# Rework of the first-block modulation start-up: row sums split over GpSimd, VectorE and TensorE, with the weight preparation and parameter transpose reordered around them

A Trainium2 kernel in raw Bass, reviewed for correctness before it was run.

## The reference

~~~python
import jax, jax.numpy as jnp
from jax import lax
import numpy as np
D_MODEL = 1024
BATCH = 1
SEQ = 512
DEPTH = 1
CHUNK = 64
HEAD_DIM = 64
N_HEADS_A = 8
N_HEADS_B = 8
WIDTH_A = N_HEADS_A * HEAD_DIM
WIDTH_B = N_HEADS_B * HEAD_DIM
Q_BLOCK = 128
LEFT_CHUNKS = 8
BAND_CHUNKS = LEFT_CHUNKS + 1
BAND = BAND_CHUNKS * CHUNK
REL_CLIP = 128
N_REL = 2 * REL_CLIP + 1
D_FF = 2816
EPS = 1e-6
N_MOD = 9
FORGET_BIAS_CENTER = 3.0
NEG_INF = -1e30
IN_SIZES = (WIDTH_A, WIDTH_A, WIDTH_A, N_HEADS_A, WIDTH_B, WIDTH_B, WIDTH_B, D_MODEL, D_MODEL)
IN_COLS = sum(IN_SIZES)
kernel_name = "hybrid_fox_chunkrel_macaron_block"
def rms_norm(x, g):
    xf = x.astype(jnp.float32)
    y = xf * lax.rsqrt(jnp.mean(xf * xf, axis=-1, keepdims=True) + EPS)
    return (y * g.astype(jnp.float32)).astype(x.dtype)
def modulate(h, shift, scale):
    return h * (1.0 + scale[:, None, :]) + shift[:, None, :]
def swiglu(h, w_gate, w_up, w_down):
    return (jax.nn.silu(h @ w_gate) * (h @ w_up)) @ w_down
def forgetting_attention(q, k, v, log_f):
    B, S, H, dh = q.shape
    nb = S // Q_BLOCK
    F = jnp.cumsum(log_f, axis=1)
    F_k = F.transpose(0, 2, 1)
    q_blocks = q.reshape(B, nb, Q_BLOCK, H, dh).transpose(1, 0, 2, 3, 4)
    F_blocks = F.reshape(B, nb, Q_BLOCK, H).transpose(1, 0, 3, 2)
    starts = jnp.arange(nb, dtype=jnp.int32) * Q_BLOCK
    k_pos = jnp.arange(S, dtype=jnp.int32)
    scale = HEAD_DIM ** -0.5
    def one_block(args):
        qb, Fq, start = args
        s = jnp.einsum('bqhd,bkhd->bhqk', qb, k).astype(jnp.float32) * scale
        s = s + Fq[..., None] - F_k[:, :, None, :]
        q_pos = start + jnp.arange(Q_BLOCK, dtype=jnp.int32)
        mask = k_pos[None, :] <= q_pos[:, None]
        s = jnp.where(mask[None, None], s, NEG_INF)
        p = jax.nn.softmax(s, axis=-1).astype(v.dtype)
        return jnp.einsum('bhqk,bkhd->bqhd', p, v)
    out = lax.map(one_block, (q_blocks, F_blocks, starts))
    return out.transpose(1, 0, 2, 3, 4).reshape(B, S, H * dh)
def chunked_relpos_attention(q, k, v, rel_bias):
    B, S, H, dh = q.shape
    nc = S // CHUNK
    qc = q.reshape(B, nc, CHUNK, H, dh)
    pad = ((0, 0), (LEFT_CHUNKS, 0), (0, 0), (0, 0), (0, 0))
    kp = jnp.pad(k.reshape(B, nc, CHUNK, H, dh), pad)
    vp = jnp.pad(v.reshape(B, nc, CHUNK, H, dh), pad)
    k_band = jnp.concatenate([kp[:, j:j + nc] for j in range(BAND_CHUNKS)], axis=2)
    v_band = jnp.concatenate([vp[:, j:j + nc] for j in range(BAND_CHUNKS)], axis=2)
    s = jnp.einsum('bnqhd,bnkhd->bnhqk', qc, k_band).astype(jnp.float32) * (HEAD_DIM ** -0.5)
    qi = jnp.arange(CHUNK, dtype=jnp.int32)
    kj = jnp.arange(BAND, dtype=jnp.int32)
    dist = LEFT_CHUNKS * CHUNK + qi[:, None] - kj[None, :]
    idx = jnp.clip(dist, -REL_CLIP, REL_CLIP) + REL_CLIP
    bias = rel_bias.astype(jnp.float32)[:, idx]
    s = s + bias[None, None]
    chunk_ids = jnp.arange(nc, dtype=jnp.int32)[:, None] - LEFT_CHUNKS + jnp.arange(BAND_CHUNKS, dtype=jnp.int32)[None, :]
    key_valid = jnp.repeat(chunk_ids >= 0, CHUNK, axis=1)
    s = jnp.where(key_valid[None, :, None, None, :], s, NEG_INF)
    p = jax.nn.softmax(s, axis=-1).astype(v.dtype)
    out = jnp.einsum('bnhqk,bnkhd->bnqhd', p, v_band)
    return out.reshape(B, S, H * dh)
def token_mixing(h, w_in, forget_b, branch_gate_b, rel_bias, branch_w_a, branch_w_b, w_out):
    B, S, _ = h.shape
    proj = h @ w_in
    offs = np.cumsum((0,) + IN_SIZES)
    qa, ka, va, fa, qb, kb, vb, ga, gb = [proj[..., int(offs[i]):int(offs[i + 1])] for i in range(len(IN_SIZES))]
    heads = lambda t, n: t.reshape(B, S, n, HEAD_DIM)
    log_f = jax.nn.log_sigmoid(fa.astype(jnp.float32) + forget_b.astype(jnp.float32))
    y_a = forgetting_attention(heads(qa, N_HEADS_A), heads(ka, N_HEADS_A), heads(va, N_HEADS_A), log_f) @ branch_w_a
    y_b = chunked_relpos_attention(heads(qb, N_HEADS_B), heads(kb, N_HEADS_B), heads(vb, N_HEADS_B), rel_bias) @ branch_w_b
    g_a = jax.nn.sigmoid(ga + branch_gate_b[:D_MODEL])
    g_b = jax.nn.sigmoid(gb + branch_gate_b[D_MODEL:])
    return (g_a * y_a + g_b * y_b) @ w_out
def setup_inputs(seed: int = 0) -> dict:
    key = jax.random.key(seed)
    ks = jax.random.split(key, 24)
    nrm = lambda k, shape, s: jax.random.normal(k, shape, jnp.float32) * s
    L, D = DEPTH, D_MODEL
    return {
        "x": nrm(ks[0], (BATCH, SEQ, D), 1.0),
        "c": nrm(ks[1], (BATCH, D), 1.0),
        "ada_w": nrm(ks[2], (L, D, N_MOD * D), 0.5 * D ** -0.5),
        "ada_b": nrm(ks[3], (L, N_MOD * D), 0.02),
        "norm_ffn1": 1.0 + nrm(ks[4], (L, D), 0.05),
        "ffn1_w_gate": nrm(ks[5], (L, D, D_FF), D ** -0.5),
        "ffn1_w_up": nrm(ks[6], (L, D, D_FF), D ** -0.5),
        "ffn1_w_down": nrm(ks[7], (L, D_FF, D), D_FF ** -0.5),
        "norm_mix": 1.0 + nrm(ks[8], (L, D), 0.05),
        "mix_w_in": nrm(ks[9], (L, D, IN_COLS), D ** -0.5),
        "forget_b": FORGET_BIAS_CENTER + nrm(ks[10], (L, N_HEADS_A), 0.1),
        "branch_gate_b": nrm(ks[11], (L, 2 * D), 0.02),
        "rel_bias": nrm(ks[12], (L, N_HEADS_B, N_REL), 0.5),
        "branch_w_a": nrm(ks[13], (L, WIDTH_A, D), WIDTH_A ** -0.5),
        "branch_w_b": nrm(ks[14], (L, WIDTH_B, D), WIDTH_B ** -0.5),
        "mix_w_out": nrm(ks[15], (L, D, D), D ** -0.5),
        "norm_ffn2": 1.0 + nrm(ks[16], (L, D), 0.05),
        "ffn2_w_gate": nrm(ks[17], (L, D, D_FF), D ** -0.5),
        "ffn2_w_up": nrm(ks[18], (L, D, D_FF), D ** -0.5),
        "ffn2_w_down": nrm(ks[19], (L, D_FF, D), D_FF ** -0.5),
        "final_norm": 1.0 + nrm(ks[20], (D,), 0.05),
    }
def reference(x, c, ada_w, ada_b, norm_ffn1, ffn1_w_gate, ffn1_w_up, ffn1_w_down,
              norm_mix, mix_w_in, forget_b, branch_gate_b, rel_bias, branch_w_a, branch_w_b,
              mix_w_out, norm_ffn2, ffn2_w_gate, ffn2_w_up, ffn2_w_down, final_norm):
    c_act = jax.nn.silu(c)
    for l in range(DEPTH):
        mod = c_act @ ada_w[l] + ada_b[l]
        sh1, sc1, g1, sh2, sc2, g2, sh3, sc3, g3 = jnp.split(mod, N_MOD, axis=-1)
        h = modulate(rms_norm(x, norm_ffn1[l]), sh1, sc1)
        x = x + 0.5 * g1[:, None, :] * swiglu(h, ffn1_w_gate[l], ffn1_w_up[l], ffn1_w_down[l])
        h = modulate(rms_norm(x, norm_mix[l]), sh2, sc2)
        x = x + g2[:, None, :] * token_mixing(h, mix_w_in[l], forget_b[l], branch_gate_b[l], rel_bias[l],
                                              branch_w_a[l], branch_w_b[l], mix_w_out[l])
        h = modulate(rms_norm(x, norm_ffn2[l]), sh3, sc3)
        x = x + 0.5 * g3[:, None, :] * swiglu(h, ffn2_w_gate[l], ffn2_w_up[l], ffn2_w_down[l])
    return rms_norm(x, final_norm)
_drawn_inputs = setup_inputs
def setup_inputs(seed=0):
    import zlib
    import numpy as np
    out = dict(_drawn_inputs(seed))
    spreads = {}
    factors = {'ada_b': 4.029,
     'norm_ffn1': 7.643,
     'norm_mix': 8.0,
     'forget_b': 64.0,
     'branch_gate_b': 50.826,
     'rel_bias': 5.314,
     'norm_ffn2': 7.763}
    for name, (base, spread) in spreads.items():
        noise = np.random.default_rng([zlib.crc32(name.encode()), seed]).standard_normal(out[name].shape)
        drawn = base * np.exp(spread * noise) if base else spread * noise
        out[name] = __import__('jax').numpy.asarray(drawn.astype(out[name].dtype))
    for name, factor in factors.items():
        out[name] = (out[name] * factor).astype(out[name].dtype)
    return out
~~~

## The kernel before

This version passed the check below.

Parts that the change does not touch are left out, as marked.

~~~python
from contextlib import ExitStack
import concourse.bass as bass
from concourse import mybir
ALU = mybir.AluOpType
ACT = mybir.ActivationFunctionType
F32 = mybir.dt.float32
F32R = mybir.dt.float32r
BF16 = mybir.dt.bfloat16
ds = bass.ds
P = 128
EPS = 1e-6
NEG_INF = -1e30
BIG = 3.0e38
def hybrid_block(nc, x, c, ada_w, ada_b, norm_ffn1, ffn1_w_gate, ffn1_w_up, ffn1_w_down,
                 norm_mix, mix_w_in, forget_b, branch_gate_b, rel_bias, branch_w_a, branch_w_b,
                 mix_w_out, norm_ffn2, ffn2_w_gate, ffn2_w_up, ffn2_w_down, final_norm, out):
    _, SEQ, D = x.shape
    DT = D // P
    TT = SEQ // P
    FF = ffn1_w_gate.shape[2]
    FT = FF // P
    HA = forget_b.shape[1]
    HB, N_REL = rel_bias.shape[1:]
    DH = 64
    WA, WB = HA * DH, HB * DH
    PAIRS = WA // P
    REL_CLIP = (N_REL - 1) // 2
    SCALE = DH ** -0.5
    N_MOD = ada_b.shape[1] // D
    UT = 8
    FREE = 2
    START = 1
    Y_START = START + 2
    assert SEQ == 512 and DT == 8 and FT == 22 and WA == WB == 512 and REL_CLIP == 128
    PARTS = [(0, 8), (8, 8), (16, 6)]
    U_GU1 = 0
    U_DN1 = U_GU1 + 2 * FT
    U_FA = U_DN1 + 3 * DT
    U_MIX = [U_FA + 1, 0]
    U_BR = [U_MIX[0] + 5 * PAIRS, 0]
    U_MIX[1] = U_BR[0] + DT // 2
    U_BR[1] = U_MIX[1] + 5 * PAIRS
    U_OUT = U_BR[1] + DT // 2
    U_GU2 = U_OUT + DT
    U_DN2 = U_GU2 + 2 * FT
    U_END = U_DN2 + 3 * DT
    OFF_A = (0, WA, 2 * WA)
    OFF_F = 3 * WA
    OFF_B = (3 * WA + HA, 3 * WA + HA + WB, 3 * WA + HA + 2 * WB)
    OFF_G = 3 * WA + HA + 3 * WB
    QKV_OFF = (OFF_A, OFF_B)
    ORDER = (1, 0)
    T_ORDER = (3, 2, 0, 1)
    T_OFF = {3: 0, 2: 512, 0: 896, 1: 1024}
    J_PIECES = ((0,), (1, 3, 2))
    PIECE_COLS = (slice(0, 512), slice(512, 1280))
    J_OFF = {0: 0, 1: 512, 3: 896, 2: 1024}
    CW = 1280
    C_N1, C_NM, C_N2, C_AB, C_GB = 0, DT, 2 * DT, 3 * DT, 3 * DT + N_MOD * DT
    C_NF = C_GB + 2 * DT
    N_PRM = C_NF + DT
    M_SH = (0, 3 * DT, 6 * DT)
    M_SC = (DT, 4 * DT, 7 * DT)
    M_G = (2 * DT, 5 * DT, 8 * DT)
    ADA0, ADA1, ADA2 = 4, FT // 2 - 1, DT // 2
    AC, AC2 = 512, 512
    ROWS_P = 3
    N_FIRST = 4
    DUMMIES = 44
    N_LAST = ADA2 * AC2 // P
    assert (ADA0 + ADA1) * AC + ADA2 * AC2 == N_MOD * D
    ctx = ExitStack()
    with ctx:
        def sb(name, shape, dt=F32, stack=None):
            if stack is None:
                return ctx.enter_context(nc.sbuf_tensor(name, shape, dt, side="right", align_bytes=128 if shape[-1] >= P else 32))
            return stack.enter_context(nc.sbuf_tensor(name, shape, dt, align_bytes=128 if shape[-1] >= P else 32))
        def sem(name):
            return ctx.enter_context(nc.semaphore(name))
        xT = sb("xT", [P, DT, SEQ])
        hH = sb("hH", [P, DT, SEQ], F32R)
        hL = sb("hL", [P, DT, SEQ], F32R)
        raw = [sb(f"raw{s}", [P, UT * P]) for s in range(2)]
        wH = [sb(f"wH{s}", [P, UT * P], F32R) for s in range(2)]
        wL = [sb(f"wL{s}", [P, UT * P], F32R) for s in range(2)]
# ... lines 86 to 94 left out
        ccol = sb("ccol", [P, DT])
        csilu = sb("csilu", [P, DT])
        fb = sb("fb", [HA, 1])
        nfb = sb("nfb", [HA, 1])
# ... lines 99 to 107 left out
        with at_start:
# ... lines 109 to 112 left out
            wL_x = [sb(f"wL_x{s}", [P, UT * P], F32R, stack=at_start) for s in range(2)]
            adas = sb("adas", [P, ADA0, DT, AC], stack=at_start)
            adasc = sb("adasc", [P, ADA0, AC], stack=at_start)
            adasp = sb("adasp", [P, ADA0, AC], stack=at_start)
        in_ffn = ExitStack()
        with in_ffn:
# ... lines 119 to 121 left out
            sg, pr = adac2[:, 0:2, :], adac2[:, 2:4, :]
            adaw = sb("adaw", [P, 2, DT // 2, AC], stack=in_ffn)
            adac = sb("adac", [P, AC], stack=in_ffn)
            adacH = sb("adacH", [P, AC], F32R, stack=in_ffn)
            adacL = sb("adacL", [P, AC], F32R, stack=in_ffn)
        in_mix = ExitStack()
        with in_mix:
# ... lines 129 to 154 left out
        bank = ctx.enter_context(nc.psum_tensor("bank", [P, 8, SEQ], F32))
        B_ADA, B_BC, B_SSQ, B_FA = 4, 4, 7, 7
        B_IDLE = 3
        B_LAST = 5
        B_ADA_START = (5, 6, 5, 6)
        B_ACC = 7
        XT_BANK = (1, 2, 5, 6)
        Y_BANK = ((0, 1, 2, 3), (4, 5, 6, 0))
        S_BANK = (2, 5)
        mod_d = nc.dram_tensor("mod_d", [1, ADA1 * AC], F32, kind="Internal").ap()
        negF_d = nc.dram_tensor("negF_d", [HA, SEQ], F32, kind="Internal").ap()
        rels_d = nc.dram_tensor("rels_d", [HB, 16, SEQ + 8], F32, kind="Internal").ap()
        relx_d = nc.dram_tensor("relx_d", [HB, SEQ + P], F32, kind="Internal").ap()
        relb_d = nc.dram_tensor("relb_d", [HB, P, SEQ], F32, kind="Internal").ap()
# ... lines 169 to 271 left out
        def sp_load(sp, base, stride, i, k, src):
# ... lines 273 to 275 left out
            sp.dma_start(raw[s][:, :n * w].rearrange("p (k n) -> p k n", k=n), src).then_inc(raw_in[s], 16)
        def sp_ada(sp, done, i, q, col, width):
            sp.wait_ge(adaw_used[q], done + i + START)
            src = ada_w.rearrange("a (p k) n -> p (a k) n", k=DT)[:, 4 * q:4 * q + 4, ds(col, width)]
            sp.dma_start(adaw[:, q, :, :width], src).then_inc(adaw_in[q], 16)
# ... lines 281 to 312 left out
        def load_first_block(eng, b):
            for q in range(2):
                for m in range(2):
                    cols = slice(m * D + b * (AC // 2), m * D + (b + 1) * (AC // 2))
                    eng.dma_start(adas[:, b, 4 * q:4 * q + 4, m * (AC // 2):(m + 1) * (AC // 2)],
                                  ada_w.rearrange("a (p k) n -> p (a k) n", k=DT)[:, 4 * q:4 * q + 4, cols]
                                  ).then_inc(adas_in[b][q], 16)
        block = ctx.enter_context(nc.Block())
        @block.sync
# ... lines 322 to 362 left out
        def _(pool):
            pool.wait_ge(consts_v, 3)
            nc.gpsimd.affine_select(out=ident[:, :], in_=ident[:, :], compare_op=ALU.not_equal, fill=1.0, base=0,
                                    pattern=[[-1, P]], channel_multiplier=1).then_inc(ident_made, 1)
            def first_rows(b):
                pool.wait_ge(adas_in[b][0], 32)
                nc.gpsimd.tensor_scalar(adasp[:, b, :], adas[:, b, 0, :], csilu[:, 0:1], None, ALU.mult).then_inc(adasp_step, 1)
                for k in range(1, ROWS_P):
                    scaled = sqx[:, 0:AC] if k % 2 else sqx[:, AC:]
                    pool.wait_ge(adasp_step, (b * ROWS_P + k) * 2 - 1 - b)
                    nc.gpsimd.tensor_scalar(scaled, adas[:, b, k, :], csilu[:, k:k + 1], None, ALU.mult).then_inc(adasp_step, 1)
                    pool.wait_ge(adasp_step, (b * ROWS_P + k) * 2 - b)
                    nc.gpsimd.tensor_tensor(adasp[:, b, :], scaled, adasp[:, b, :], ALU.add).then_inc(adasp_step, 1)
            def relative_table():
                pool.wait_ge(unit_done, 2)
# ... lines 378 to 411 left out
            for n in range(4):
                pool.wait_ge(ms_done, n + 1)
                nc.gpsimd.tensor_tensor(nrm[:, 1, :], nrm[:, 0, :], mhalf[:, :], ALU.pow).then_inc(pow_done, 1)
                if n == 0:
# ... lines 416 to 418 left out
                    def row_out(i):
                        pool.wait_ge(mod_done, i + 1 + START)
                        pool.dma_start(mod_d[:, ds(i * AC, AC)], modrow).then_inc(modrow_out, 16)
                    row_out(0)
                    relative_table()
# ... lines 424 to 445 left out
        def _(act):
            def wait_apart(s, v):
                act.wait_ge(s, v)
            def prep(base, stride, i, k, n=UT):
# ... lines 450 to 456 left out
                nc.scalar.activation(wH[s][:, :n * P], raw[s][:, :n * P], ACT.Copy).then_inc(hi_done, 1)
            def first_prep(u, units):
                r, h, _, landed_in = first_slot(u if u < N_FIRST else u - N_FIRST)
                act.wait_ge(landed_in, 16 if u < N_FIRST else 32)
                if units:
                    act.wait_ge(unit_done, units)
                nc.scalar.activation(h[:, :], r[:, :], ACT.Copy).then_inc(hi_done, 1)
            def normed(n):
                for d in range(DT):
                    if n == 0 and d == 2:
# ... lines 467 to 603 left out
            act.wait_ge(c_in, 16)
            nc.scalar.activation(csilu[:, :], ccol[:, :], ACT.Silu).then_inc(c_act, 1)
            for t in range(TT):
                act.wait_ge(x_in[t], 16)
# ... lines 608 to 644 left out
        def _(dve):
            V = nc.vector
# ... lines 647 to 649 left out
            def prep(base, stride, i, k, n=UT):
# ... lines 651 to 655 left out
                V.tensor_tensor(wL[s][:, :n * P], raw[s][:, :n * P], f32(wH[s][:, :n * P]), ALU.subtract).then_inc(lo_done, 1)
            def ada_rows(done, i, rows, width, acc):
                for k in rows:
                    q, r = k // 4, k % 4
                    if r == 0:
                        dve.wait_ge(adaw_in[q], i * 16 + 16 * (done + 1))
                    if k == 0:
                        ins = V.tensor_scalar(acc, adaw[:, q, r:r + 1, :width], csilu[:, 0:1], None, ALU.mult)
                    else:
                        dve.wait_ge(ada_step, i * 8 + (8 * done + k))
                        ins = V.scalar_tensor_tensor(out=acc, in0=adaw[:, q, r:r + 1, :width], scalar=csilu[:, k:k + 1],
                                                     in1=acc, op0=ALU.mult, op1=ALU.add)
                    ins.then_inc(ada_step, 1)
                    if r == 3:
                        dve.wait_ge(ada_step, i * 8 + (8 * done + 4 * q + 4))
                        dve.sem_inc(adaw_used[q], 1)
            def ada_row(i):
# ... lines 673 to 676 left out
            def mean_squares(n):
                if n == 0:
                    dve.wait_ge(ssq_x, TT)
                    src = ssq0[:, :]
                else:
                    dve.wait_ge(ssq_ps, n)
                    src = bank[:, B_SSQ, 0:TT]
                V.tensor_scalar(nrm[:, 0, :], src, 1.0 / D, EPS, ALU.mult, ALU.add).then_inc(ms_done, 1)
            def rstd(n):
                if n:
                    mean_squares(n)
                dve.wait_ge(pow_done, n + 1)
                V.scalar_tensor_tensor(out=nrm[:, 2, :], in0=nrm[:, 1, :], scalar=-0.5, in1=nrm[:, 1, :],
                                       op0=ALU.mult, op1=ALU.mult).then_inc(newton, 1)
                dve.wait_ge(newton, 3 * n + 1)
                V.tensor_tensor(nrm[:, 3, :], nrm[:, 2, :], nrm[:, 0, :], ALU.mult).then_inc(newton, 1)
                dve.wait_ge(newton, 3 * n + 2)
                V.scalar_tensor_tensor(out=nrm[:, 4, :], in0=nrm[:, 3, :], scalar=1.5, in1=nrm[:, 1, :],
                                       op0=ALU.add, op1=ALU.mult).then_inc(newton, 1)
                dve.wait_ge(newton, 3 * n + 3)
            def normed(n):
                rstd(n)
                V.tensor_tensor(diag[:, :, :], ident[:, :].rearrange("p (a b) -> p a b", a=1).to_broadcast([P, TT, P]),
                                nrm[:, 4, :].rearrange("p (a b) -> p a b", b=1).to_broadcast([P, TT, P]),
                                ALU.mult).then_inc(diag_done, 1)
                if n == 0:
                    first_rows(0, 4, DT)
                    first_prep(0)
                dve.wait_ge(bc_done, n + 1)
                if n == 0:
                    dve.wait_ge(xt_done, DT)
                else:
                    dve.wait_ge(gs_done, n)
                for b in range(DT // 2):
                    if n == 0:
                        if b:
                            first_rows(b, ROWS_P, DT)
                        first_columns(b)
                    for d in (2 * b, 2 * b + 1):
                        if b >= 1:
                            dve.wait_ge(hL_done, n * DT + d - 1)
                        V.scalar_tensor_tensor(out=tmp[:, d % 2, :], in0=xT[:, d, :], scalar=gs[:, n, d:d + 1],
                                               in1=bank[:, B_BC, :], op0=ALU.mult, op1=ALU.mult).then_inc(tmp_done, 1)
                    for d in (2 * b, 2 * b + 1):
                        dve.wait_ge(hH_done, n * DT + d + 1)
                        V.scalar_tensor_tensor(out=hL[:, d, :], in0=tmp[:, d % 2, :], scalar=mod[:, M_SH[n] + d:M_SH[n] + d + 1],
                                               in1=f32(hH[:, d, :]), op0=ALU.add, op1=ALU.subtract).then_inc(hL_done, 1)
                    if n == 0 and b < 2:
                        for u in ((1,), (2, 3))[b]:
                            first_prep(u)
            def first_prep(u):
                r, h, l, _ = first_slot(u if u < N_FIRST else u - N_FIRST)
                dve.wait_ge(hi_done, u + 1)
                V.tensor_tensor(l[:, :], r[:, :], f32(h[:, :]), ALU.subtract).then_inc(lo_done, 1)
            def first_rows(b, k0, k1):
                acc = bank[:, B_ACC, :]
                for k in range(k0, k1):
                    if k == k0 or k % 4 == 0:
                        dve.wait_ge(adas_in[b][k // 4], 32)
                    out = adasc[:, b, :] if k == DT - 1 else acc
                    if k == ROWS_P:
                        ins = V.tensor_scalar(out, adas[:, b, k, :], csilu[:, k:k + 1], None, ALU.mult)
                    else:
                        dve.wait_ge(adas_step, b * (DT - ROWS_P) + k - ROWS_P)
                        ins = V.scalar_tensor_tensor(out=out, in0=adas[:, b, k, :], scalar=csilu[:, k:k + 1],
                                                     in1=acc, op0=ALU.mult, op1=ALU.add)
                    ins.then_inc(adas_step, 1)
            def first_columns(b):
                def pick(t, c0, stride):
                    return t[:, c0:c0 + 2 * stride].rearrange("p (a d) -> p a d", a=2)
                if b == 0:
                    dve.wait_ge(prm_done, 1)
                dve.wait_ge(adas_sum, b + 1)
                out = pick(mod, 0, DT)[:, :, 2 * b:2 * b + 2]
                sums = bank[:, B_ADA_START[b], 0:8].rearrange("p (s a d) -> p s a d", s=2, a=2)
                V.tensor_tensor(out, sums[:, 0], pick(prm, C_AB, DT)[:, :, 2 * b:2 * b + 2], ALU.add).then_inc(mod_first, 1)
                dve.wait_ge(mod_first, 3 * b + 1)
                V.tensor_tensor(out, sums[:, 1], out, ALU.add).then_inc(mod_first, 1)
                dve.wait_ge(mod_first, 3 * b + 2)
                V.scalar_tensor_tensor(out=gs[:, 0, 2 * b:2 * b + 2], in0=mod[:, DT + 2 * b:DT + 2 * b + 2], scalar=1.0,
                                       in1=prm[:, C_N1 + 2 * b:C_N1 + 2 * b + 2], op0=ALU.add, op1=ALU.mult).then_inc(mod_first, 1)
                dve.wait_ge(mod_first, 3 * b + 3)
                if b == ADA0 - 1:
                    for q in range(2):
                        dve.sem_inc(adaw_used[q], START)
            def scale_columns(n, g_col):
                V.scalar_tensor_tensor(out=gs[:, n, :], in0=mod[:, M_SC[n]:M_SC[n] + DT], scalar=1.0,
                                       in1=prm[:, g_col:g_col + DT], op0=ALU.add, op1=ALU.mult).then_inc(gs_done, 1)
            def gate_up(n, u0, ada):
                def product(i, j):
                    dve.wait_ge(silu_done[n][j], i + 1 + START)
                    dve.wait_ge(unit_done, i * 4 + (u0 + 2 * j + 2))
                    dve.wait_ge(actL_done[n], i * 2 + START)
                    V.tensor_tensor(pr[:, j, :], sg[:, j, :], bank[:, 2 * j + 1, :], ALU.mult).then_inc(prod_done[n][j], 1)
                def lo(i, j):
                    dve.wait_ge(actH_done[n], i * 2 + j + 1)
                    V.tensor_tensor(actL[:, ds(i * 2 + j, 1), :], pr[:, j:j + 1, :], f32(actH[:, ds(i * 2 + j, 1), :]),
                                    ALU.subtract).then_inc(actL_done[n], 1)
                def body(i):
                    for k in range(4):
                        j = k // 2
                        if ada and k == 3:
                            dve.wait_ge(ada_hi, i)
                            V.tensor_tensor(adacL[:, :], adac[:, :], f32(adacH[:, :]), ALU.subtract).then_inc(ada_lo, 1)
# ... lines 781 to 783 left out
                        if k % 2:
                            lo(i, j)
                        if ada and k < 3:
                            ada_rows(-1, i, (range(4), range(4, 7), range(7, 8))[k], AC,
                                     adac[:, :].rearrange("p (a n) -> p a n", a=1))
                        if ada and k == 3:
                            ada_row(i)
                if ada:
                    for j in range(2):
                        first_prep(N_FIRST + j)
                        product(0, j)
                    for j in range(2):
# ... lines 796 to 799 left out
            def residual(m, j, i, b, u):
                dve.wait_ge(unit_done, u)
                V.scalar_tensor_tensor(out=xT[:, ds(i * 2 + j, 1), :], in0=bank[:, b:b + 1, :],
                                       scalar=gres[:, m, ds(i * 2 + j, 1)], in1=xT[:, ds(i * 2 + j, 1), :],
                                       op0=ALU.mult, op1=ALU.add).then_inc(x_done[m][j], 1)
            def add_squares(m, j, i):
                if isinstance(i, int) and 2 * i + j == DT - 1:
                    return
                dve.wait_ge(sq_done[m], i * 2 + j + 1)
                dve.wait_ge(ssqa_done[m], i * 2 + j + START)
                V.tensor_tensor(ssqa[:, :], ssqa[:, :], tmp[:, j, :], ALU.add).then_inc(ssqa_done[m], 1)
            def down(n, m, u0, ada):
                def columns():
                    c0, c1 = ADA0 * AC // P, (ADA0 + ADA1) * AC // P
                    dve.wait_ge(ada_sum, ADA1 + 1)
                    V.tensor_tensor(mod[:, c0:c1], bank[:, B_ADA, 0:c1 - c0], prm[:, C_AB + c0:C_AB + c1], ALU.add).then_inc(mod_done, 1)
                    dve.wait_ge(mod_done, ADA1 + 1 + START)
                    V.tensor_scalar(gres[:, 0, :], mod[:, M_G[0]:M_G[0] + DT], 0.5, None, ALU.mult).then_inc(cols_done, 1)
# ... lines 818 to 820 left out
                def body(i):
                    for k in range(6):
                        if ada and isinstance(i, int) and i == 0 and k == 2:
                            columns()
                        if k % 3 == 2:
# ... lines 826 to 837 left out
            def forget_sums():
# ... lines 839 to 841 left out
                dve.wait_ge(fa_sem, 3)
                V.tensor_tensor(z[:, 0, :], z[:, 2, :], z[:, 3, :], ALU.add).then_inc(fa_sem, 1)
                dve.wait_ge(fa_act, 4)
                V.tensor_tensor(z[:, 5, :], z[:, 5, :], z[:, 4, :], ALU.mult).then_inc(fa_sem, 1)
                dve.wait_ge(fa_sem, 5)
                V.tensor_tensor(z[:, 0, :], z[:, 0, :], z[:, 5, :], ALU.add).then_inc(fa_sem, 1)
                dve.wait_ge(fa_sem, 6)
                V.tensor_tensor_scan(z[:, 5, :], ones[0:HA, 0:1].to_broadcast([HA, SEQ]), z[:, 0, :], 0.0,
                                     ALU.mult, ALU.add).then_inc(negF_done, 1)
            def pairs(br):
                u0 = U_MIX[br]
                def body(i, first=False):
                    for pp in range(2):
# ... lines 855 to 900 left out
                        def out_sum(h):
                            rows = head_rows(h)
                            dve.wait_ge(olo_part[h], g + 1)
                            V.tensor_tensor(osum[rows, :], bank[rows, S_BANK[h], :], osum[rows, :], ALU.add).then_inc(o_summed[h], 1)
                        def out_lo(h):
                            rows = head_rows(h)
                            dve.wait_ge(ohi[h], g + 1)
                            V.tensor_tensor(oL[rows, ds(i * 2 + pp, 1), :], osum[rows, :].rearrange("p (a n) -> p a n", a=1),
                                            f32(oH[rows, ds(i * 2 + pp, 1), :]), ALU.subtract).then_inc(o_ready[h], 1)
                        biased_scores(0)
                        biased_scores(1)
# ... lines 912 to 929 left out
            def branch(br):
                u0 = U_BR[br]
                with dve.Fori(0, DT // 4) as i:
                    for k in range(2):
                        dve.wait_ge(unit_done, i * 2 + u0 + k + 1)
                        for e in range(2):
                            t = ds(i * 4 + 2 * k + e, 1)
                            dve.wait_ge(gates_done, i * 4 + (DT * br + 2 * k + e + 1))
                            if br == 0:
                                V.tensor_tensor(ymix[:, t, :], bank[:, 2 + 2 * k + e:3 + 2 * k + e, :], gbuf[:, t, :],
                                                ALU.mult).then_inc(y_done, 1)
                            else:
                                V.tensor_tensor(gbuf[:, t, :], bank[:, 2 + 2 * k + e:3 + 2 * k + e, :], gbuf[:, t, :],
                                                ALU.mult).then_inc(y_done, 1)
                        if br == 1:
                            for e in range(2):
                                t = ds(i * 4 + 2 * k + e, 1)
                                dve.wait_ge(y_done, i * 4 + DT + 2 * k + e + 1 + Y_START)
                                V.tensor_tensor(ymix[:, t, :], ymix[:, t, :], gbuf[:, t, :], ALU.add).then_inc(yadd_done, 1)
                        prep(u0, 2, i, k + 2)
                        if br == 1:
                            for e in range(2):
                                t = ds(i * 4 + 2 * k + e, 1)
                                dve.wait_ge(yhi, i * 4 + (2 * k + e + 1))
                                V.tensor_tensor(hL[:, t, :], ymix[:, t, :], f32(hH[:, t, :]), ALU.subtract).then_inc(yH_ready, 1)
            dve.sem_inc(lo_done, FREE)
            for first in (prod_done[0] + prod_done[1] + [mod_done] + x_done[0] + x_done[1] + x_done[2]
                          + actL_done + ssqa_done + [biased, d_free[1]] + o_ready):
                dve.sem_inc(first, START)
            dve.sem_inc(y_done, Y_START)
            V.memset(ident[:, :], 0.0).then_inc(consts_v, 1)
            V.memset(ones[:, :], 1.0).then_inc(consts_v, 1)
            V.memset(mhalf[:, :], -0.5).then_inc(consts_v, 1)
            dve.wait_ge(consts_v, 2)
            V.tensor_copy(onesr[:, :], ones[:, 0:2]).then_inc(onesr_made, 1)
            dve.wait_ge(c_act, 1)
            mean_squares(0)
            first_rows(0, ROWS_P, 4)
            dve.wait_ge(fb_in, 16)
            V.tensor_scalar(nfb[:, :], fb[:, :], -1.0, None, ALU.mult).then_inc(fa_sem, 1)
            normed(0)
            gate_up(0, U_GU1, True)
            dve.wait_ge(relx_out, 16)
            V.memset(ssqa[:, :], 0.0).then_inc(cols_done, 1)
            down(0, 0, U_DN1, True)
            normed(1)
            dve.wait_ge(ada_sum, ADA1 + 2)
            V.tensor_tensor(mod[:, N_MOD * DT - N_LAST:], bank[:, B_LAST, 0:N_LAST],
                            prm[:, C_AB + N_MOD * DT - N_LAST:C_AB + N_MOD * DT], ALU.add).then_inc(mod_done, 1)
            dve.wait_ge(mod_done, ADA1 + 2 + START)
            scale_columns(2, C_N2)
            V.tensor_scalar(gres[:, 2, :], mod[:, M_G[2]:M_G[2] + DT], 0.5, None, ALU.mult).then_inc(cols_done, 1)
            prep(U_FA, 0, 0, 2)
            dve.wait_ge(fa_act, 2)
            V.tensor_scalar(fgate[:, 0, :], fgate[:, 1, :], 1.0, -1.0, ALU.add, ALU.add).then_inc(fa_sem, 1)
            dve.wait_ge(fa_sem, 2)
            V.tensor_tensor(fgate[:, 5, :], fgate[:, 1, :], fgate[:, 0, :], ALU.subtract).then_inc(fa_sem, 1)
            pairs(0)
            V.memset(ssqa[:, :], 0.0).then_inc(cols_done, 1)
# ... lines 989 to 998 left out
            out_projection(DT // 2 - 1)
            normed(2)
            gate_up(1, U_GU2, False)
            V.memset(ssqa[:, :], 0.0).then_inc(cols_done, 1)
# ... lines 1003 to 1010 left out
        def _(pe):
            T = nc.tensor
# ... lines 1013 to 1017 left out
                return wH[s][:, k * P:(k + 1) * P], wL[s][:, k * P:(k + 1) * P]
            def dense(u, s, o, rhs, ks, first, last, at=0):
                if at == 0:
                    pe.wait_ge(lo_done, u + 1 + FREE)
                for n, k in enumerate(ks):
                    ins = three(o, tile(s, at + n), (rhs[0][:, k, :], rhs[1][:, k, :]), first and n == 0,
                                last and n == len(ks) - 1)
                return ins
            h = (hH, hL)
            a = (actH, actL)
            o_ = (oH, oL)
            def h_unit(u, s, o, ks=range(DT)):
                return dense(u, s, o, h, ks, ks[0] == 0, ks[-1] == DT - 1, ks[0])
            def first_sums(b):
                for n in range(2 * AC // P):
                    if n == 0:
                        pe.wait_ge(adasp_step, (b + 1) * (2 * ROWS_P - 1))
                    if n == AC // P:
                        pe.wait_ge(adas_step, (b + 1) * (DT - ROWS_P))
                    cols = slice(n % (AC // P) * P, (n % (AC // P) + 1) * P)
                    ins = T.matmul(bank[:, B_ADA_START[b], n:n + 1], (adasp, adasc)[n // (AC // P)][:, b, cols], ones[:, 0:1],
                                   start=True, stop=True)
                ins.then_inc(adas_sum, 1)
            def first_units():
                def tiles(u, b):
                    _, wh, wl, _ = first_slot(u)
                    pe.wait_ge(lo_done, u + 1 + FREE)
                    for t in (2 * b, 2 * b + 1):
                        pe.wait_ge(hL_done, t + 1)
                        cols = slice(t * P, (t + 1) * P)
                        ins = three(bank[:, u, :], (wh[:, cols], wl[:, cols]), (hH[:, t, :], hL[:, t, :]), t == 0, t == DT - 1)
                    if b == DT // 2 - 1:
                        ins.then_inc(unit_done, 1)
                dummies(24)
                tiles(0, 0)
                tiles(1, 0)
                first_sums(1)
                dummies(20)
                tiles(0, 1)
                tiles(1, 1)
                tiles(2, 0)
                tiles(2, 1)
                first_sums(2)
                tiles(3, 0)
                tiles(3, 1)
                tiles(0, 2)
                tiles(1, 2)
                first_sums(3)
                tiles(2, 2)
                tiles(3, 2)
                for u in range(N_FIRST):
                    tiles(u, 3)
            def two_units(u, banks, ready):
                LAG = 3
                for k in range(DT + LAG):
                    for n in range(2):
                        t = k - n * LAG
                        if 0 <= t < DT:
                            if t == 0:
                                pe.wait_ge(lo_done, u + n + 1 + FREE)
                            if n == 0:
# ... lines 1079 to 1093 left out
            def token_squares(m):
# ... lines 1095 to 1100 left out
                ins.then_inc(ssq_ps, 1)
            def dummies(n):
                for _ in range(n):
                    T.matmul(bank[:, B_IDLE, 0:2 * P], ident[:, :].bitcast(BF16)[:, 0:P], ident[:, :].bitcast(BF16), start=True, stop=True)
            def spread(n):
                if n:
                    dummies(14)
                pe.wait_ge(diag_done, n + 1)
                for t in range(TT):
                    ins = T.matmul(bank[:, B_BC, t * P:(t + 1) * P], ones[:, :], diag[:, t, :], start=True, stop=True)
                ins.then_inc(bc_done, 1)
                if n:
                    dummies(18)
            def gate_up(n, u0, ready, ada):
                def body(i, k0):
# ... lines 1116 to 1120 left out
                if ada:
                    first_units()
                else:
                    two_units(u0, (0, 1), ready)
                    body(0, 2)
                with pe.Fori(1, FT // 2) as i:
                    body(i, 0)
            def down(n, m, u0, ada):
                def body(i):
                    for k in range(6):
# ... lines 1131 to 1142 left out
                        if ada and isinstance(i, int) and k == 1:
                            pe.wait_ge(modrows_in, 16)
                            pe.wait_ge(mod_done, ADA1 + START)
                            rows = ADA1 * AC // P
                            T.transpose(bank[:, B_ADA, :rows], modrows, ident[:rows, :rows]).then_inc(ada_sum, 1)
                if ada:
                    body(0)
                with pe.Fori(int(ada), DT // 2) as i:
                    body(i)
            def pairs(br):
                u0 = U_MIX[br]
                def body(i, q_made=False):
                    for pp in range(2):
# ... lines 1156 to 1181 left out
                        def values(hh):
# ... lines 1183 to 1191 left out
                            ins.then_inc(pv_done, 1)
                        if not (q_made and pp == 0):
                            pe.wait_ge(d_free[0], g * 3 + 1)
                            unit(0, 0).then_inc(unit_done, 1)
# ... lines 1196 to 1219 left out
            def branch(br):
# ... lines 1221 to 1223 left out
                with pe.Fori(0, DT // 4) as i:
                    for k in range(2):
# ... lines 1226 to 1228 left out
                        for q, e in [(q, e) for q in range(PAIRS) for e in range(2)]:
                            if k == e == 0 and q == PAIRS - 1:
                                pe.wait_ge(o_ready[1], PAIRS * (br + 1) + START)
                            cols = slice((q * 2 + e) * P, (q * 2 + e + 1) * P)
                            ins = three(bank[:, 2 + 2 * k + e, :], (wH[s][:, cols], wL[s][:, cols]),
                                        (oH[:, q, :], oL[:, q, :]), q == 0, q == PAIRS - 1)
                        ins.then_inc(unit_done, 1)
            for first in (s_done, pv_done):
                pe.sem_inc(first, START)
            pe.wait_ge(ident_made, 1)
            dummies(DUMMIES)
            for t in range(TT):
                pe.wait_ge(x_in[t], 16)
            for d in range(DT):
                if d >= 4:
                    pe.wait_ge(xt_done, d - 3)
                for t in range(TT):
                    ins = T.transpose(bank[:, XT_BANK[d % 4], t * P:(t + 1) * P], xin[:, t, d * P:(d + 1) * P], ident[:, :])
                ins.then_inc(xt_psum, 1)
            pe.wait_ge(prm_loaded, 16 * 6)
            T.transpose(bank[:, 0, :N_PRM], prm_in[:N_PRM, :], ident[:N_PRM, :N_PRM]).then_inc(prm_T, 1)
            dummies(12)
            spread(0)
            dummies(8)
            pe.wait_ge(onesr_made, 1)
            pe.wait_ge(xt_done, DT)
            first_sums(0)
            gate_up(0, U_GU1, 0, True)
            down(0, 0, U_DN1, True)
            last_sums(range(0, 8))
            token_squares(0)
            last_sums(range(8, N_LAST)).then_inc(ada_sum, 1)
            spread(1)
            two_units(U_FA, (B_FA, 0), DT)
            pe.wait_ge(qL_zeroed, 1)
            pairs(0)
            branch(0)
            pairs(1)
            branch(1)
            with pe.Fori(0, DT // 2) as i:
                for k in range(2):
                    pe.wait_ge(x_done[1][k], i + START)
                    if k == 0:
                        pe.wait_ge(lo_done, i * 2 + U_OUT + k + 1 + FREE)
                        for q in range(DT):
                            pe.wait_ge(yH_ready, q + 1)
                            ins = three(bank[:, k, :], tile((U_OUT + k) % 2, q), (hH[:, q, :], hL[:, q, :]),
                                        q == 0, q == DT - 1)
                    else:
                        ins = h_unit(i * 2 + U_OUT + k, (U_OUT + k) % 2, bank[:, k, :])
                    ins.then_inc(unit_done, 1)
            token_squares(1)
            spread(2)
            gate_up(1, U_GU2, 2 * DT, False)
            down(1, 2, U_DN2, False)
# ... lines 1284 to 1296 left out
_INS = ['x', 'c', 'ada_w', 'ada_b', 'norm_ffn1', 'ffn1_w_gate', 'ffn1_w_up', 'ffn1_w_down', 'norm_mix', 'mix_w_in',
        'forget_b', 'branch_gate_b', 'rel_bias', 'branch_w_a', 'branch_w_b', 'mix_w_out', 'norm_ffn2', 'ffn2_w_gate',
        'ffn2_w_up', 'ffn2_w_down', 'final_norm']
_OUTS = [((1, 512, 1024), 'float32')]
def kernel(**inputs):
# ... lines 1302 to 1307 left out
    for name in _INS:
        a = _np.ascontiguousarray(inputs[name])
        arrays[f"in_{name}_dram"] = a
        args.append(nc.dram_tensor(f"in_{name}_dram", a.shape, _mybir.dt.from_np(a.dtype), kind="ExternalInput").ap())
    for i, (shape, dtype) in enumerate(_OUTS):
        dt = _mybir.dt.from_np(_np.dtype(dtype))
        args.append(nc.dram_tensor(f"out_{i}_dram", shape, dt, kind="ExternalOutput").ap())
# ... lines 1315 to 1318 left out
~~~

## The change

The first four blocks of the adaptive modulation projection are summed on GpSimd and VectorE, each before its own normalised tiles in `normed(0)` can be made. The change gives GpSimd two of the eight rows per block instead of three. The last two, three, one and zero rows of blocks 0 to 3 go straight to TensorE as fp32 matmuls of `adas` against `csilu`, and VectorE keeps the rest. It also prepares the first weight units earlier, starts block 3's rows while VectorE would wait for block 2's sums, and moves the parameter transpose behind `spread(0)`.

~~~diff
--- before.py
+++ after.py
@@ -63,9 +63,11 @@
     M_SC = (DT, 4 * DT, 7 * DT)
     M_G = (2 * DT, 5 * DT, 8 * DT)
     ADA0, ADA1, ADA2 = 4, FT // 2 - 1, DT // 2
     AC, AC2 = 512, 512
-    ROWS_P = 3
+    ROWS_P = 2
+    ROWS_PE = ((6, 7), (5, 6, 7), (7,), ())
+    ROWS_V = [DT - len(rows) for rows in ROWS_PE]
     N_FIRST = 4
     DUMMIES = 44
     N_LAST = ADA2 * AC2 // P
     assert (ADA0 + ADA1) * AC + ADA2 * AC2 == N_MOD * D
@@ -699,19 +701,27 @@
                 V.tensor_tensor(diag[:, :, :], ident[:, :].rearrange("p (a b) -> p a b", a=1).to_broadcast([P, TT, P]),
                                 nrm[:, 4, :].rearrange("p (a b) -> p a b", b=1).to_broadcast([P, TT, P]),
                                 ALU.mult).then_inc(diag_done, 1)
                 if n == 0:
-                    first_rows(0, 4, DT)
+                    first_rows(0, 4, ROWS_V[0])
                     first_prep(0)
+                    first_prep(1)
                 dve.wait_ge(bc_done, n + 1)
                 if n == 0:
                     dve.wait_ge(xt_done, DT)
                 else:
                     dve.wait_ge(gs_done, n)
                 for b in range(DT // 2):
                     if n == 0:
-                        if b:
-                            first_rows(b, ROWS_P, DT)
+                        if b in (1, 2):
+                            first_rows(b, ROWS_P, ROWS_V[b])
+                        if b == 1:
+                            first_prep(2)
+                            first_prep(3)
+                        if b == 2:
+                            first_rows(3, ROWS_P, 4)
+                        if b == 3:
+                            first_rows(3, 4, ROWS_V[3])
                         first_columns(b)
                     for d in (2 * b, 2 * b + 1):
                         if b >= 1:
                             dve.wait_ge(hL_done, n * DT + d - 1)
@@ -720,25 +730,23 @@
                     for d in (2 * b, 2 * b + 1):
                         dve.wait_ge(hH_done, n * DT + d + 1)
                         V.scalar_tensor_tensor(out=hL[:, d, :], in0=tmp[:, d % 2, :], scalar=mod[:, M_SH[n] + d:M_SH[n] + d + 1],
                                                in1=f32(hH[:, d, :]), op0=ALU.add, op1=ALU.subtract).then_inc(hL_done, 1)
-                    if n == 0 and b < 2:
-                        for u in ((1,), (2, 3))[b]:
-                            first_prep(u)
             def first_prep(u):
                 r, h, l, _ = first_slot(u if u < N_FIRST else u - N_FIRST)
                 dve.wait_ge(hi_done, u + 1)
                 V.tensor_tensor(l[:, :], r[:, :], f32(h[:, :]), ALU.subtract).then_inc(lo_done, 1)
             def first_rows(b, k0, k1):
                 acc = bank[:, B_ACC, :]
+                done = sum(n - ROWS_P for n in ROWS_V[:b])
                 for k in range(k0, k1):
                     if k == k0 or k % 4 == 0:
                         dve.wait_ge(adas_in[b][k // 4], 32)
-                    out = adasc[:, b, :] if k == DT - 1 else acc
+                    out = adasc[:, b, :] if k == ROWS_V[b] - 1 else acc
                     if k == ROWS_P:
                         ins = V.tensor_scalar(out, adas[:, b, k, :], csilu[:, k:k + 1], None, ALU.mult)
                     else:
-                        dve.wait_ge(adas_step, b * (DT - ROWS_P) + k - ROWS_P)
+                        dve.wait_ge(adas_step, done + k - ROWS_P)
                         ins = V.scalar_tensor_tensor(out=out, in0=adas[:, b, k, :], scalar=csilu[:, k:k + 1],
                                                      in1=acc, op0=ALU.mult, op1=ALU.add)
                     ins.then_inc(adas_step, 1)
             def first_columns(b):
@@ -747,16 +755,19 @@
                 if b == 0:
                     dve.wait_ge(prm_done, 1)
                 dve.wait_ge(adas_sum, b + 1)
                 out = pick(mod, 0, DT)[:, :, 2 * b:2 * b + 2]
-                sums = bank[:, B_ADA_START[b], 0:8].rearrange("p (s a d) -> p s a d", s=2, a=2)
+                sums = bank[:, B_ADA_START[b], 0:12].rearrange("p (s a d) -> p s a d", s=3, a=2)
+                done = sum(4 if rows else 3 for rows in ROWS_PE[:b])
                 V.tensor_tensor(out, sums[:, 0], pick(prm, C_AB, DT)[:, :, 2 * b:2 * b + 2], ALU.add).then_inc(mod_first, 1)
-                dve.wait_ge(mod_first, 3 * b + 1)
-                V.tensor_tensor(out, sums[:, 1], out, ALU.add).then_inc(mod_first, 1)
-                dve.wait_ge(mod_first, 3 * b + 2)
+                for s in range(1, 3 if ROWS_PE[b] else 2):
+                    done += 1
+                    dve.wait_ge(mod_first, done)
+                    V.tensor_tensor(out, sums[:, s], out, ALU.add).then_inc(mod_first, 1)
+                dve.wait_ge(mod_first, done + 1)
                 V.scalar_tensor_tensor(out=gs[:, 0, 2 * b:2 * b + 2], in0=mod[:, DT + 2 * b:DT + 2 * b + 2], scalar=1.0,
                                        in1=prm[:, C_N1 + 2 * b:C_N1 + 2 * b + 2], op0=ALU.add, op1=ALU.mult).then_inc(mod_first, 1)
-                dve.wait_ge(mod_first, 3 * b + 3)
+                dve.wait_ge(mod_first, done + 2)
                 if b == ADA0 - 1:
                     for q in range(2):
                         dve.sem_inc(adaw_used[q], START)
             def scale_columns(n, g_col):
@@ -964,11 +975,11 @@
             V.tensor_copy(onesr[:, :], ones[:, 0:2]).then_inc(onesr_made, 1)
             dve.wait_ge(c_act, 1)
             mean_squares(0)
             first_rows(0, ROWS_P, 4)
+            normed(0)
             dve.wait_ge(fb_in, 16)
             V.tensor_scalar(nfb[:, :], fb[:, :], -1.0, None, ALU.mult).then_inc(fa_sem, 1)
-            normed(0)
             gate_up(0, U_GU1, True)
             dve.wait_ge(relx_out, 16)
             V.memset(ssqa[:, :], 0.0).then_inc(cols_done, 1)
             down(0, 0, U_DN1, True)
@@ -1032,13 +1043,19 @@
                 for n in range(2 * AC // P):
                     if n == 0:
                         pe.wait_ge(adasp_step, (b + 1) * (2 * ROWS_P - 1))
                     if n == AC // P:
-                        pe.wait_ge(adas_step, (b + 1) * (DT - ROWS_P))
+                        pe.wait_ge(adas_step, sum(n_v - ROWS_P for n_v in ROWS_V[:b + 1]))
                     cols = slice(n % (AC // P) * P, (n % (AC // P) + 1) * P)
                     ins = T.matmul(bank[:, B_ADA_START[b], n:n + 1], (adasp, adasc)[n // (AC // P)][:, b, cols], ones[:, 0:1],
                                    start=True, stop=True)
                 ins.then_inc(adas_sum, 1)
+            def first_parts(b):
+                pe.wait_ge(adas_in[b][1], 32)
+                for e in range(AC // P):
+                    for k in ROWS_PE[b]:
+                        T.matmul(bank[:, B_ADA_START[b], 8 + e:9 + e], adas[:, b, k, e * P:(e + 1) * P], csilu[:, k:k + 1],
+                                 start=k == ROWS_PE[b][0], stop=k == DT - 1)
             def first_units():
                 def tiles(u, b):
                     _, wh, wl, _ = first_slot(u)
                     pe.wait_ge(lo_done, u + 1 + FREE)
@@ -1047,17 +1064,19 @@
                         cols = slice(t * P, (t + 1) * P)
                         ins = three(bank[:, u, :], (wh[:, cols], wl[:, cols]), (hH[:, t, :], hL[:, t, :]), t == 0, t == DT - 1)
                     if b == DT // 2 - 1:
                         ins.then_inc(unit_done, 1)
-                dummies(24)
+                dummies(20)
                 tiles(0, 0)
                 tiles(1, 0)
+                first_parts(1)
                 first_sums(1)
                 dummies(20)
                 tiles(0, 1)
                 tiles(1, 1)
                 tiles(2, 0)
                 tiles(2, 1)
+                first_parts(2)
                 first_sums(2)
                 tiles(3, 0)
                 tiles(3, 1)
                 tiles(0, 2)
@@ -1244,15 +1263,16 @@
                     pe.wait_ge(xt_done, d - 3)
                 for t in range(TT):
                     ins = T.transpose(bank[:, XT_BANK[d % 4], t * P:(t + 1) * P], xin[:, t, d * P:(d + 1) * P], ident[:, :])
                 ins.then_inc(xt_psum, 1)
+            dummies(12)
+            spread(0)
             pe.wait_ge(prm_loaded, 16 * 6)
             T.transpose(bank[:, 0, :N_PRM], prm_in[:N_PRM, :], ident[:N_PRM, :N_PRM]).then_inc(prm_T, 1)
-            dummies(12)
-            spread(0)
-            dummies(8)
             pe.wait_ge(onesr_made, 1)
             pe.wait_ge(xt_done, DT)
+            pe.wait_ge(c_act, 1)
+            first_parts(0)
             first_sums(0)
             gate_up(0, U_GU1, 0, True)
             down(0, 0, U_DN1, True)
             last_sums(range(0, 8))
~~~

## The check

The check is the build for the chip, then a run in the instruction-level simulator with its race detector on. The run must end, and the outputs must be finite and agree with the reference within bounds. The ways it can end:

A. it passes
B. a data race: two accesses to the same memory (SBUF, PSUM or DRAM) that nothing orders, a PSUM bank conflict among them
C. a semaphore race: a wait that different increments can meet, or an increment or clear that is not ordered with a wait and can change what the wait sees
D. deadlock or hang: instructions wait on each other for ever, whether the build finds the cycle, the simulator stops, or the run times out
E. NaN or inf turns up in an output or on the way
F. wrong values: finite, but they differ from the reference by more than the check allows
G. a read of memory that was never written or still holds another tile's data, or an access out of bounds
H. the build refuses the kernel: no space, an operand or instruction that the hardware rules do not allow, or a check of the builder such as low-precision accumulation
I. the chip stops the program with an error

## The review, before the run

Row split: `ROWS_V` is [6, 5, 7, 8]. With GpSimd rows 0–1 and `ROWS_PE`, every row 0–7 of each block is summed exactly once. `first_parts` uses the same `(p k)` layout for `adas` and `csilu`, so the values are right.

GpSimd counts: each block adds 3 to `adasp_step`. The waits are 1 and 2 for block 0, then 4 and 5 for block 1. PE waits `(b + 1) * 3`. Only `sqx[:, 0:AC]` is used now, but each rewrite waits for all earlier steps. Safe.

VectorE counts: cumulative `adas_step` is 4, 7, 12, 18, and PE waits for the same sums. The `done` offset of `first_rows` is 0, 4, 7, 12. Safe.

`mod_first`: 4, 4, 4 and 3 increments. The waits for block 0 are 1, 2, 3, 4, and for block 3 they are 13, 14, 15. Block 3 never reads columns 8–11. Safe.

PSUM banks 5 and 6:
- `first_parts(0)` follows `pe.wait_ge(xt_done, DT)`, so the x-transpose copies are out.
- `first_parts(2)` reuses bank 5 after tiles that waited for `hL_done` 4, hence after `first_columns(0)`.
- Each column's group closes before the next `start`. The Trainium skill's PSUM page says `start` clears written-bits over the bank and not data, so finished columns survive.
- The later `adas_sum` increment covers these matmuls in PE order.

TensorE inputs: `c_act` and `adas_in[b][1]` at 32 are waited for, and all PE rows lie in 5–7. `adas` is released only after `adas_sum` 4. Safe.

Parameter transpose: bank 0 is next written by `tiles(0, 0)`. That waits for `hL_done`, which lies behind `prm_done`. `spread(0)` needs the squares, the pow and the Newton steps, none of which waits for the transpose, so no cycle is visible.

Moved preparation: `first_prep(1)` now precedes block 0's `tmp` products, and units 2 and 3 precede block 1's. This needs ScalarE to make units 0 and 1 before `normed(0)`, and units 2 and 3 at its `d == 2` branch before that step's `tmp_done` wait. Those lines are not shown. If unit 1 were made at `d == 2`, VectorE and ScalarE would wait on each other.

Least trusted place: the accumulator `acc = bank[:, B_ACC, :]`, a single PSUM row shared by all blocks. At `b == 2` VectorE runs `first_rows(2, 2, 7)` and then at once `first_rows(3, ROWS_P, 4)`.
- The last op of block 2 (k = 6) reads `acc` as `in1`, writes `adasc[:, 2, :]` and raises `adas_step` to 12.
- The next op (block 3, k = 2) takes the `if k == ROWS_P:` arm. It is a `tensor_scalar` that overwrites `acc`.
- Its only wait is `adas_in[3][0]`, a DMA semaphore that says nothing about the k = 6 op. Nothing waits for `adas_step` 12 before the write; the first such wait is 13, at k = 3.

Before the change, every block's first write came after `first_columns(b - 1)`. That waited on `adas_sum`, and so on the previous block's last row step. The early start of block 3 removes this edge for one pair.

It is a write after read on one in-order engine, so values would probably survive. The rest of the kernel does not rely on engine order for this hazard. `normed` waits for `hL_done` at exactly `n * DT + d - 1` before rewriting `tmp`, although ScalarE's read is already covered by `hH_done`. `product` waits for VectorE's own `actL_done` before rewriting `pr`. Such exact guards suggest the detector wants a semaphore even within one engine.

Chances: A 32%, B 48%, C 2%, D 12%, E 1%, F 2%, G 1%, H 1%, I 1%.

Forecast: B.

## The result

The version failed with a data race.

~~~text
RaceCondition: Single-core race (core 0)
WRITE(bank) without proper synchronization with prior op READ(bank) which is DVE instruction #41, but this WRITE is only synchronized with DVE instructions through #40.
Prior Instruction I-2154 : DVE TensorScalarPtr wait:S[adas_step]>=11 out=[dt.float32@adasc_set+1024:[[2048, 128], [1, 512]]] in=[dt.float32@adas_set+11264:[[16384, 128], [1, 512]], dt.float32@csilu_set+6:[[8, 128], [1, 1]], dt.float32@bank_set+3584:[[4096, 128], [1, 512]]] op0=AluOpType.mult reverse0=False op1=AluOpType.add reverse1=False apply_transpose=False is_tensor_scalar_addr=False is_scalar_tensor_tensor=True is_tensor_tensor_scan=False negate_second_output=False  update:S[adas_step]++1
Current Instruction I-2156 : DVE TensorScalarPtr wait:S[adas_in3_0]>=32 out=[dt.float32@bank_set+3584:[[4096, 128], [1, 512]]] in=[dt.float32@adas_set+13312:[[16384, 128], [1, 512]], dt.float32@csilu_set+2:[[8, 128], [1, 1]]] op0=AluOpType.mult reverse0=False op1=AluOpType.bypass reverse1=False apply_transpose=False is_tensor_scalar_addr=False is_scalar_tensor_tensor=False is_tensor_tensor_scan=False negate_second_output=False  update:S[adas_step]++1
~~~

## The repair

A later version passed the same check. Against the failing version:

~~~diff
--- before.py
+++ after.py
@@ -736,22 +736,23 @@
                 dve.wait_ge(hi_done, u + 1)
                 V.tensor_tensor(l[:, :], r[:, :], f32(h[:, :]), ALU.subtract).then_inc(lo_done, 1)
             def first_rows(b, k0, k1):
                 acc = bank[:, B_ACC, :]
                 done = sum(n - ROWS_P for n in ROWS_V[:b])
                 for k in range(k0, k1):
                     if k == k0 or k % 4 == 0:
                         dve.wait_ge(adas_in[b][k // 4], 32)
                     out = adasc[:, b, :] if k == ROWS_V[b] - 1 else acc
+                    if k > ROWS_P or b:
+                        dve.wait_ge(adas_step, done + k - ROWS_P)
                     if k == ROWS_P:
                         ins = V.tensor_scalar(out, adas[:, b, k, :], csilu[:, k:k + 1], None, ALU.mult)
                     else:
-                        dve.wait_ge(adas_step, done + k - ROWS_P)
                         ins = V.scalar_tensor_tensor(out=out, in0=adas[:, b, k, :], scalar=csilu[:, k:k + 1],
                                                      in1=acc, op0=ALU.mult, op1=ALU.add)
                     ins.then_inc(adas_step, 1)
             def first_columns(b):
                 def pick(t, c0, stride):
                     return t[:, c0:c0 + 2 * stride].rearrange("p (a d) -> p a d", a=2)
                 if b == 0:
                     dve.wait_ge(prm_done, 1)
                 dve.wait_ge(adas_sum, b + 1)
~~~

## Which parts matter

Each of these was run through the same check:

- only the part of the repair at lines 745 to 745 (from `if k == ROWS_P:`) of the failing version: passed the check
- only the part of the repair at lines 748 to 748 (from `dve.wait_ge(adas_step, done + k - ROWS_P)`) of the failing version: failed with a data race ("RaceCondition: Single-core race (core 0) / READ(bank) without proper synchronization with prior op WRITE(bank) which is DVE instruction #6, but this READ is only synchronized with DVE instructions through #2. / Prior Instruction I-2078 : DVE TensorScalarPtr wait:S[adas_in0_0]>=32 out=[dt.float32@bank_set+3584:[[4096, 128], [1, 512]]] in=[dt.float32@adas_set+1024:[[16384, 128], [1, 512]], dt.float32@csilu_set+2:[[8, 128], [1, 1]]] op0=AluOpType.mult reverse0=False op1=AluOpType.bypass reverse1=False apply_transpose=False is_tensor_scalar_addr=False is_sca")

## Why

The fault is a write after read on the shared accumulator `acc = bank[:, B_ACC, :]`. The new loop body calls `first_rows(b, ROWS_P, ROWS_V[b])` at `b == 2` and then directly `first_rows(3, ROWS_P, 4)`.

The offsets in the message identify both instructions. `adas` holds 8 rows of 512 per block.
- **I-2154:** `adas_set+11264` is (2·8+6)·512, which is block 2, row 6. It reads `bank_set+3584` = 7·512, bank 7, as `in1`. It writes `adasc_set+1024`, block 2's result. Its wait is `done + k - ROWS_P` = 7+6−2 = 11, and its increment takes `adas_step` to 12.
- **I-2156:** `adas_set+13312` is (3·8+2)·512, which is block 3, row 2. It overwrites bank 7.

Block 3's row 2 takes the arm `if k == ROWS_P:`. In the failing version the wait on `adas_step` sits only in the `else` arm. The new write therefore waits only for `adas_in3_0`, which a DMA raises and which says nothing about I-2154. The last VectorE progress waited for was `adas_step` 11, raised by block 2's row 5. That is consistent with the message, which finds synchronization only through #40 while the read is #41.

Before the change the unguarded first op was harmless. `first_rows(b, ROWS_P, DT)` for b of 1 to 3 always came after `first_columns(b - 1)`. That call waits for `adas_sum`, which TensorE raises only after waiting for all of block b−1's `adas_step` counts. Starting block 3 before `first_columns(2)` drops this edge for the pair 2→3 only. Blocks 1 and 2 still start behind `first_columns(0)` and `first_columns(1)`.

The repair adds `if k > ROWS_P or b:` with the wait in front of the branch. For block 3, row 2 the wait is 12+2−2 = 12, exactly the increment of I-2154. The writer now waits for the reader's completion, so this adds the missing order rather than hiding the access from the detector. The same new wait for blocks 1 (4) and 2 (7) repeats an order already held. Block 0's first op is left out, since no earlier `adas_step` increment precedes it.

The runs of parts agree. The insertion at line 745 alone passed; the old wait then remains in the `else` arm as a duplicate. Removing the wait at line 748 alone failed with another race, on a read of bank 7 after I-2078, which is block 0's row 2 (`adas_set+1024`). The printed message is cut before the current instruction, but the code makes block 0's row 3 the next reader of `acc`. So the deletion is only tidying, and is safe only together with the insertion.

The rest of the change has no part in the fault: the row split, `first_parts`, the three-way sums in `first_columns`, the earlier `first_prep` calls, and the moved transpose and `nfb`. All of it is in the version that passed with the line 745 insertion alone. A narrower cure, adding the wait before a block's first op only when `b == 3`, would follow from the same arithmetic (not run).

The evidence does not settle whether values would ever have been wrong: the detector stopped the run first.

## On a chip

Nothing shown establishes harm on a chip: both accesses come from VectorE, which the Trainium skill's TensorE page describes as strict FIFO, and the later op overwrites in the same order in which the earlier op reads. The skill's VectorE page ("VectorE: DVE Perf Modes") does measure same-engine read-after-write without a semaphore returning stale data, but gives no measurement for this write after read. The bank collision of its PSUM page concerns two different engines, or two TensorE writes, and does not apply to this pair.

## The review in hindsight

The review was right in both cause and letter. The deciding step was to follow `acc` across calls instead of only checking that counts match. It took the last op of block 2 (k = 6, raising `adas_step` to 12) and the first op of block 3 (the `if k == ROWS_P:` arm), and observed: "Nothing waits for `adas_step` 12 before the write; the first such wait is 13, at k = 3." The tool names exactly this pair.

It also found the edge that used to protect the pair, through `first_columns(b - 1)` and `adas_sum`, and why only block 3 lost it.

Its inference that the detector wants a semaphore within one engine, drawn from guards such as `hL_done` before rewriting `tmp`, was borne out by the message.

The earlier paragraph on VectorE counts ended in "Safe.", which holds for the counts alone. That paragraph compared sums and offsets only and did not ask what guards the first op of each block. The review asked that question further on, under its least trusted place. The deadlock worry about moved `first_prep` calls depended on lines left out above and was rightly kept as a lesser chance; the later passing runs keep those moves.

## What to carry to other kernels

When work is moved earlier to fill a stall, list the buffers it overwrites and find which wait used to order that overwrite behind the last reader. The order may have come through a call that the work now precedes. In a loop over blocks with one shared accumulator, check the first op of each block separately, because it may take a branch without the loop's usual wait. Under this race detector, program order on VectorE was not enough, for a write after a read as well as for a read after a write.
